# A change to a kernel

A Trainium2 kernel in raw Bass. Each change is traced through the code before it is run; then its result is given, and at the end why.

## The inputs

From the reference program:

~~~python
D_MODEL = 1024
BATCH = 1
SEQ = 128
DEPTH = 1
DEC_BATCH = 1
DEC_SEQ = 512
PAST_LEN = 128
GRID_W = 64
N_FOURIER_GROUPS = 4
FOURIER_GROUP_DIM = 128
D_FOURIER = N_FOURIER_GROUPS * FOURIER_GROUP_DIM
RWKV_HEAD_DIM = 64
D_RWKV = D_MODEL
N_RWKV_HEADS = D_RWKV // RWKV_HEAD_DIM
LORA_W = 64
LORA_A = 64
LORA_G = 128
N_DIR = 2
SHORT_CONV = 3
GN_EPS = 64e-5
N_EXPERTS = 16
CAPACITY_FACTOR = 2
D_EXPERT = 2048
LN_EPS = 1e-5
DEEPNORM_ALPHA = (2.0 * DEPTH) ** 0.25
DEEPNORM_BETA = (8.0 * DEPTH) ** -0.25
IN_WIDTHS = (D_FOURIER, 3 * D_RWKV, N_DIR * LORA_W, N_DIR * LORA_A, LORA_G, D_MODEL, D_MODEL)
D_IN = sum(IN_WIDTHS)
SPLIT_POINTS = tuple(sum(IN_WIDTHS[:i + 1]) for i in range(len(IN_WIDTHS) - 1))
kernel_name = "fnet_rwkv7_ec_moe_diffusion_step"
_drawn_inputs = setup_inputs
def setup_inputs(seed: int = 0) -> dict:
    key = jax.random.key(seed)
    ks = iter(jax.random.split(key, 40))
    nrm = lambda shape, s: jax.random.normal(next(ks), shape, jnp.float32) * s
    D, R, H, N, E, L = D_MODEL, D_RWKV, N_RWKV_HEADS, RWKV_HEAD_DIM, N_EXPERTS, DEPTH
    conv_center = jnp.zeros((SHORT_CONV, 1), jnp.float32).at[SHORT_CONV // 2].set(1.0)
    return {
        "x_prompt": nrm((BATCH, SEQ, D), 1.0),
        "x_sample": nrm((DEC_BATCH, DEC_SEQ, D), 1.0),
        "state_fwd": nrm((DEC_BATCH, L, H, N, N), 0.5),
        "state_bwd": nrm((DEC_BATCH, L, H, N, N), 0.5),
        "c": nrm((DEC_BATCH, D), 1.0),
        "c_ctx": nrm((D,), 1.0),
        "w_ada": nrm((L, D, 6 * D), 0.5 * D ** -0.5),
        "b_ada": nrm((L, 6 * D), 0.02),
        "w_in": nrm((L, D, D_IN), D ** -0.5),
        "conv_w": conv_center + nrm((L, SHORT_CONV, 3 * R), 0.2),
        "w_decay0": jax.random.uniform(next(ks), (L, N_DIR, R), jnp.float32, -6.0, -1.0),
        "w_decay_up": nrm((L, N_DIR, LORA_W, R), 0.1 * LORA_W ** -0.5),
        "a0": nrm((L, N_DIR, R), 0.1),
        "a_up": nrm((L, N_DIR, LORA_A, R), 0.1 * LORA_A ** -0.5),
        "g_up": nrm((L, LORA_G, R), LORA_G ** -0.5),
        "k_k": 0.85 + nrm((L, R), 0.05),
        "k_a": 1.0 + nrm((L, R), 0.05),
        "r_k": nrm((L, H, N), 0.1),
        "gn_g": 1.0 + nrm((L, R), 0.05),
        "gn_b": nrm((L, R), 0.02),
        "w_fo": nrm((L, D_FOURIER, D), D_FOURIER ** -0.5),
        "w_ro": nrm((L, R, D), R ** -0.5),
        "w_out": nrm((L, D, D), DEEPNORM_BETA * D ** -0.5),
        "ln1_g": 1.0 + nrm((L, D), 0.05),
        "ln1_b": nrm((L, D), 0.02),
        "w_router": nrm((L, D, E), D ** -0.5),
        "w_e1": nrm((L, E, D, D_EXPERT), D ** -0.5),
        "w_e3": nrm((L, E, D, D_EXPERT), D ** -0.5),
        "w_e2": nrm((L, E, D_EXPERT, D), DEEPNORM_BETA * D_EXPERT ** -0.5),
        "ln2_g": 1.0 + nrm((L, D), 0.05),
        "ln2_b": nrm((L, D), 0.02),
    }
def setup_inputs(seed=0):
    import zlib
    import numpy as np
    out = dict(_drawn_inputs(seed))
    spreads = {}
    factors = {'state_fwd': 8.0,
     'state_bwd': 8.0,
     'w_decay_up': 7.616,
     'gn_g': 27.6,
     'gn_b': 64.0,
     'ln1_b': 2.833,
     'ln2_b': 2.772}
    for name, (base, spread) in spreads.items():
        noise = np.random.default_rng([zlib.crc32(name.encode()), seed]).standard_normal(out[name].shape)
        drawn = base * np.exp(spread * noise) if base else spread * noise
        out[name] = __import__('jax').numpy.asarray(drawn.astype(out[name].dtype))
    for name, factor in factors.items():
        out[name] = (out[name] * factor).astype(out[name].dtype)
    return out
~~~

## The kernel

This version passes the check below. Parts that the changes do not touch are left out, as marked.

~~~python
from contextlib import ExitStack
import numpy as np
import concourse.bass as bass
from concourse import mybir
F32, F32R, BF16 = mybir.dt.float32, mybir.dt.float32r, mybir.dt.bfloat16
ALU = mybir.AluOpType
ACT = mybir.ActivationFunctionType
P = 128
DM = 1024
KD = DM // P
LAT, CTX = 512, 128
TOK = LAT + CTX
NT = TOK // P
CT = NT - 1
HD = 64
# ... lines 16 to 21 left out
CAP = CAP_L + CAP_C
FQ = 4
FW = DE // FQ
LEVELS = 7
DECAY = float(np.exp(-0.5))
# ... lines 27 to 31 left out
def shape_constants():
    c = {}
    c["ident"] = np.eye(P, dtype=np.float32)
    half = np.arange(P) // HD
# ... lines 36 to 46 stand in the diff
    c["reset"] = reset
    def dft(n):
        a = 2.0 * np.pi * ((np.arange(n)[:, None] * np.arange(n)[None, :]) % n) / n
        return np.cos(a) / np.sqrt(n), np.sin(a) / np.sqrt(n)
    cc, sc = dft(P)
    c["dft_ch"] = np.concatenate([cc, sc], 1).astype(np.float32)
    cl, sl = dft(LAT)
    c["dft_lat"] = np.stack([cl, -sl]).astype(np.float32)
    cx, sx = dft(CTX)
    c["dft_ctx"] = np.concatenate([cx, -sx], 1).astype(np.float32)
    c["iota_slot"] = np.tile(np.arange(1, CAP + 1, dtype=np.float32), (P, 1))
# ... lines 58 to 60 left out
def front_phase(nc, d, ident, x, hT, lora):
    CW, CP, NR = 256, 4, 6
    RW = CP * CW
    NL = 3 * P
    with ExitStack() as ctx:
        sb = lambda n, s: ctx.enter_context(nc.sbuf_tensor(n, s, F32))
        sem = lambda n: ctx.enter_context(nc.semaphore(n))
# ... lines 68 to 77 left out
        wide = [ctx.enter_context(nc.psum_tensor(f"ps_in{j}", [P, 1024], F32)) for j in range(4)]
# ... lines 79 to 86 left out
        s_z, s_zs, s_f, s_fs, s_fo = sem("s_dft1_mm"), sem("s_dft1_sb"), sem("s_dft2_mm"), sem("s_dft2_sb"), sem("s_dft_out")
# ... lines 88 to 90 left out
        def _(sp):
# ... lines 92 to 96 left out
            for t in range(NT):
                src = d["x_sample"][0, t * P:(t + 1) * P, :] if t < CT else d["x_prompt"][0]
# ... lines 99 to 125 left out
        def modulated(eng, k):
            for c0, c1, j in ((0, LAT, 0), (LAT, TOK, 1)):
                src, dst = wide[k % 3][:, c0:c1], hT[:, k, c0:c1]
                if k % 2 == 0:
                    ins = eng.tensor_scalar(dst, src, modT[:, 1, k, j:j + 1], modT[:, 0, k, j:j + 1], ALU.mult, ALU.add)
                else:
                    ins = eng.activation(dst, src, ACT.Identity, scale=modT[:, 1, k, j:j + 1], bias=modT[:, 0, k, j:j + 1])
            return ins
        @block.vector
        def _(v):
# ... lines 136 to 140 left out
            def biased(r):
                v.wait_ge(s_mm, r + 1)
                for c in range(CP):
                    rows = slice(32 * c, 32 * c + 2)
                    dst = head[:, r, c * CW:(c + 1) * CW] if r < 2 else mod[rows, r, :]
                    ins = v.tensor_tensor(dst, ps_mod[rows, 0:CW], bias[rows, r, :], ALU.add)
# ... lines 147 to 166 left out
        def _(pe):
# ... lines 168 to 218 left out
            for g in range(FG):
                if g >= 1:
                    pe.wait_ge(s_zs, g)
# ... lines 222 to 224 left out
                last.then_inc(s_z, 1)
                pe.wait_ge(s_zs, g + 1)
# ... lines 227 to 238 left out
        def _(act):
# ... lines 240 to 245 left out
            for n, f in enumerate((ACT.Tanh, ACT.Copy, ACT.Sigmoid)):
# ... lines 247 to 249 left out
            for g in range(FG):
                act.wait_ge(s_z, g + 1)
                if g >= 2:
                    act.wait_ge(s_f, g - 1)
                act.activation(z[:, g % 2, 0:CT, :], wide[0][:, :].rearrange("p (t n) -> p t n", t=CT), ACT.Copy)
                act.activation(z[:, g % 2, CT, :], wide[1][:, 0:2 * P], ACT.Copy)
                act.drain().then_inc(s_zs, 1)
# ... lines 257 to 278 stand in the diff
        sb = lambda n, s, dt=F32: ctx.enter_context(nc.sbuf_tensor(n, s, dt))
# ... lines 280 to 286 stand in the diff
        r, k, v_, kk = sb("r_T", [P, TOK]), sb("k_T", [P, TOK]), sb("v_T", [P, TOK]), sb("kk_T", [P, TOK])
        bonus = [sb(f"bonus{n}", [P, TOK]) for n in range(2)]
# ... lines 289 to 291 left out
        AR = [[sb(f"AR{m}{n}", [P, NT, 2, P]) for n in range(2)] for m in range(2)]
        K = [sb(f"K{n}", [P, TOK]) for n in range(2)]
        B = [sb(f"B{n}", [P, TOK]) for n in range(2)]
        Kt = [[sb(f"Kt{m}{n}", [P, NT, P]) for n in range(2)] for m in range(2)]
        Bt = [[sb(f"Bt{m}{n}", [P, NT, P]) for n in range(2)] for m in range(2)]
        Vt = [sb(f"Vt{m}", [P, NT, P]) for m in range(2)]
        half, eT = sb("half_total", [P, 2, NT]), [sb(f"exp_total{m}", [P, 2, 2, NT]) for m in range(2)]
# ... lines 299 to 306 stand in the diff
        state_out = sb("state_out", [P, 2, P])
        F = [ctx.enter_context(nc.psum_tensor(f"ps_scan{n}", [P, 1024], F32)) for n in range(4)]
        bank = lambda n: F[n // 2][:, n % 2 * 512:(n % 2 + 1) * 512]
        b_z, b_dt, b_dtt = (lambda s: bank(2 * s)), (lambda s: bank(2 * s + 1)), (lambda s: bank(4 + s))
# ... lines 311 to 316 stand in the diff
        s_const, s_masks, s_parps, s_clear = sem("s_scan_const"), sem("s_masks"), sem("s_par_ps"), sem("s_states_clear")
        s_wr, s_wup, s_wg, s_stin = [sem("s_w_rkv0"), sem("s_w_rkv1")], sem("s_w_up"), sem("s_w_g"), sem("s_state_in")
        s_turn, s_kk = sem("s_turn"), sem("s_kk")
        s_cur, s_job, s_free = sem("s_par_cur"), sem("s_front_mm"), sem("s_front_read")
        s_mid, s_sig, s_sq, s_rt = sem("s_conv_mid"), sem("s_sigmoids"), sem("s_k_squared"), sem("s_norm_root")
        s_conv, s_G, s_e, s_eu, s_kb, s_bon = (sem("s_conv"), sem("s_G"), sem("s_exp"), sem("s_exp_used"), sem("s_kb"),
# ... lines 323 to 329 stand in the diff
                                                 sem("s_u_sb"), sem("s_state_mm"), sem("s_state_next"))
# ... lines 331 to 334 left out
            sem("s_var_eps"), sem("s_std"), sem("s_yg"), sem("s_yg_out"))
# ... lines 336 to 344 stand in the diff
        def tiles(eng, body):
# ... lines 346 to 351 left out
        def _(sp):
            for name, tile, r0, n in rows:
                a = d[name]
                if name == "r_k":
                    src = a[0].rearrange("(j h) n -> j (h n)", h=2)
                elif len(a.shape) == 3:
                    src = a[0].rearrange("t (j p) -> (t j) p", p=P)
                else:
                    src = a.rearrange("a (j p) -> (a j) p", p=P)
                sp.dma_start(par_rows[r0:r0 + n, tile, :], src).then_inc(s_const, 16)
            sp.dma_start(headones[:, :], d["headones"]).then_inc(s_const, 16)
            sp.dma_start(causal_f, d["causal"]).then_inc(s_const, 16)
            sp.dma_start(levels_f, d["levels"]).then_inc(s_const, 16)
            sp.dma_start(reset[:, :], d["reset"]).then_inc(s_const, 16)
            def await_(signal, value):
                sp.wait_ge(signal, value)
                sp.sem_inc(s_turn, 1)
            def load_rkv(i, n):
                sp.dma_start(w_rkv[n % 2][:, :, :], w_in[:, :, bass.ds(COL_RKV + n * DM + i * P, P)]).then_inc(s_wr[n % 2], 16)
            def loads(i, first=False):
# ... lines 372 to 379 left out
                for dr, src in enumerate((d["state_fwd"], d["state_bwd"])):
                    for h in range(2):
                        sp.dma_start(state_in[dr][h * HD:(h + 1) * HD, h * HD:(h + 1) * HD],
                                     src[0, 0].rearrange("h a b -> (h a) b")[bass.ds(i * P + h * HD, HD), :]).then_inc(s_stin, 16)
# ... lines 384 to 388 left out
            def store_states(i):
                await_(s_sos, i + 1)
                for dr, dst in enumerate((d["new_state_fwd"], d["new_state_bwd"])):
                    for h in range(2):
                        sp.dma_start(dst[0, 0].rearrange("h a b -> (h a) b")[bass.ds(i * P + h * HD, HD), :],
                                     state_out[h * HD:(h + 1) * HD, dr, h * HD:(h + 1) * HD]).then_inc(s_sout, 16)
            def store_tile(i):
                await_(s_yg, i + 1)
                sp.dma_start(d["yg"][:, bass.ds(i, 1), :].rearrange("p a n -> p (a n)"), yg).then_inc(s_ygo, 16)
# ... lines 398 to 425 left out
        def _(g_):
# ... lines 427 to 446 stand in the diff
                m_off(0)
# ... lines 448 to 454 stand in the diff
            chunks = lambda t: t.rearrange("p (t n) -> p t n", t=NT)
            ps = F[3][:, 0:TOK]
            def front(n, i, m):
                c = cur[m]
                done = lambda j: act.wait_ge(s_job, NJ * i + JOBS.index(j) + 1)
                if n in (J_R, J_K, J_V):
# ... lines 461 to 463 left out
                    act.activation((r, k, v_)[n][:, :], ps, ACT.Copy, scale=c[:, C_CONV1 + n:C_CONV1 + n + 1]).then_inc(s_mid, 1)
# ... lines 465 to 476 left out
                if n == J_VT:
                    done(n)
                    act.activation(Vt[m][:, :, :], chunks(ps), ACT.Copy).then_inc(s_free, 1)
                if n == J_ST:
                    done(n)
                    act.activation(S[m][0][:, :], ps[:, 0:P], ACT.Copy)
                    act.activation(S[m][1][:, :], ps[:, P:2 * P], ACT.Copy).then_inc(s_free, 1)
                if n in (J_KT0, J_BT0, J_KT1, J_BT1):
                    done(n)
                    dst = {J_KT0: Kt[m][0], J_BT0: Bt[m][0], J_KT1: Kt[m][1], J_BT1: Bt[m][1]}[n]
                    act.activation(dst[:, :, :], chunks(ps), ACT.Copy).then_inc(s_free, 1)
                for at, dr, which in ((J_RATE1, 0, (0, 1)), (J_VT, 0, (2,)), (J_BT0, 1, (0, 1)), (J_NONE1, 1, (2,))):
# ... lines 489 to 495 left out
                    for q in which:
                        src, scale = exps[q]
                        e = 3 * dr + q
                        if e == 1:
                            act.wait_ge(s_kk, i + 1)
                        if e >= 2:
                            act.wait_ge(s_eu, 6 * i + e - 1)
                        act.activation((e1, e2)[e % 2][:, :], src[:, :], ACT.Exp, scale=scale).then_inc(s_e, 1)
            def norm(n, i):
# ... lines 505 to 510 left out
                if n == 2:
                    act.wait_ge(s_g, i + 1)
                    act.activation(e1[:, :], ps, ACT.Copy).then_inc(s_gs, 1)
            def part(i, n, kind):
                for dr in range(2):
                    c = latent(dr, n) if n < CT else CT
                    if kind == "X":
                        act.wait_ge(s_x, i * 2 * NT + 2 * n + dr + 1)
                        act.activation(Xs[dr][:, :], b_chain(dr)[:, 0:P], ACT.Copy).then_inc(s_xs, 1)
                    if kind == "U":
                        act.wait_ge(s_u, i * 2 * NT + 2 * n + dr + 1)
                        act.activation(U(dr, c), b_chain(dr)[:, P:2 * P], ACT.Copy).then_inc(s_us, 1)
            def body(i, m, first, last):
# ... lines 524 to 542 stand in the diff
                part(i, CT, "X")
                part(i, CT, "U")
                act.wait_ge(s_y, i + 1)
                act.activation(y, F[0][:, 0:TOK], ACT.Copy).then_inc(s_ys, 1)
                act.wait_ge(s_so, i + 1)
                act.wait_ge(s_sout, 64 * i + 64)
                act.activation(state_out[:, :, :], bank(5)[:, 0:2 * P].rearrange("p (e n) -> p e n", e=2), ACT.Copy).then_inc(s_sos, 1)
            for n in range(17):
                front(n, 0, 0)
            tiles(act, body)
            for n in range(NG):
                norm(n, KD - 1)
        @block.tensor
        def _(pe):
# ... lines 557 to 560 left out
            def front(n, i, m):
                if n not in JOBS:
                    return
                pe.wait_ge(s_free, NJ * i + JOBS.index(n) + 1)
                if n in (J_R, J_K, J_V):
                    pe.wait_ge(s_wr[n % 2], (32 * i + (16, 16, 32)[n]) if n % 2 == 0 else 16 * i + 16)
                    for c0, c1 in wide:
                        for kt in range(KD):
                            last = pe.matmul(F[3][:, c0:c1], w_rkv[n % 2][:, kt, :], hT[:, kt, c0:c1], start=(kt == 0), stop=(kt == KD - 1))
                if n in (J_DEC0, J_DEC1, J_RATE0, J_RATE1):
                    w, x = (w_dec, lora[0]) if n in (J_DEC0, J_DEC1) else (w_rate, lora[1])
                    a = LORA * (n in (J_DEC1, J_RATE1))
                    pe.wait_ge(s_wup, 32 * i + 32)
                    for c0, c1 in wide:
                        last = pe.matmul(F[3][:, c0:c1], w[a:a + LORA, :], x[a:a + LORA, c0:c1], start=True, stop=True)
                if n == J_NORM:
                    pe.wait_ge(s_sq, i + 1)
                    for c0, c1 in wide:
                        last = pe.matmul(F[3][:, c0:c1], headones[:, :], e2[:, c0:c1], start=True, stop=True)
                if n == J_ST:
                    pe.wait_ge(s_stin, 64 * i + 64)
                    for dr in range(2):
                        last = pe.transpose(F[3][:, dr * P:(dr + 1) * P], state_in[dr][:, :], ident[:, :])
                if n in (J_VT, J_KT0, J_BT0, J_KT1, J_BT1):
                    src = {J_VT: v_, J_KT0: K[0], J_BT0: B[0], J_KT1: K[1], J_BT1: B[1]}[n]
                    if n != J_VT:
                        pe.wait_ge(s_kb, 2 * i + 1 + (n in (J_KT1, J_BT1)))
                    for t in range(NT):
                        last = pe.transpose(F[3][:, t * P:(t + 1) * P], src[:, t * P:(t + 1) * P], ident[:, :])
                if n == J_BONUS:
                    pe.wait_ge(s_bon, i + 1)
                    for c0, c1 in wide:
                        last = pe.matmul(F[3][:, c0:c1], headones[:, :], bonus[m][:, c0:c1], start=True, stop=True)
                last.then_inc(s_job, 1)
            def norm(n, i, fronts):
                if n == 0:
                    pe.wait_ge(s_free, NJ * fronts + 1)
# ... lines 598 to 613 left out
            def pair_products(i, m, n):
                g = ORDER[n]
                for dr in range(2):
                    for h in range(2):
                        p = NPROB * n + 2 * dr + h
                        hs = slice(h * HD, (h + 1) * HD)
# ... lines 620 to 663 stand in the diff
                    p0 = NPROB * POS[c] + 2 * dr
                    X, Ups, Sps = [b_chain(dr)[:, a * P:(a + 1) * P] for a in range(3)]
                    if kind == "X":
                        if c != CT:
                            pe.wait_ge(s_sp, i * 2 * CT + 2 * n + dr + 1)
                        for h in range(2):
                            cs = slice(h * HD, (h + 1) * HD)
                            last = pe.matmul(X[:, cs], NRR[:, p0 + h, 0, :], Vt[m][:, c, cs], start=(c == CT or h == 0), stop=(c == CT),
                                             skip_group_check=True)
                        if c != CT:
                            last = pe.matmul(X, AR[m][dr][:, c, 0, :], Sp(dr, c), start=False, stop=True, skip_group_check=True)
# ... lines 675 to 697 left out
            def body(i, m, first, last):
# ... lines 699 to 701 left out
                for n in range(NG):
                    pair_products(i, m, n)
                    if not first:
                        norm(n, i - 1, i + 1)
                pe.wait_ge(s_am, i * NG * NPROB + NG * NPROB)
# ... lines 707 to 730 stand in the diff
                part(i, m, CT, "S")
                output(m, 2)
# ... lines 733 to 735 left out
                for dr in range(2):
                    last_ = pe.transpose(bank(5)[:, dr * P:(dr + 1) * P], Sctx[dr][:, :], ident[:, :])
                last_.then_inc(s_so, 1)
            pe.wait_ge(s_masks, 1)
            for n in range(17):
                front(n, 0, 0)
            tiles(pe, body)
            for n in range(NG):
                norm(n, KD - 1, KD)
        @block.vector
        def _(v):
            chunks = lambda t: t[:, :].rearrange("p (t n) -> p t n", t=NT)
            ps = F[3]
            v.wait_ge(s_parps, 1)
# ... lines 750 to 755 stand in the diff
            v.sem_inc(s_ygo, 16)
            v.sem_inc(s_free, 1)
            def decays(i, dr, half_):
                if half_ == 0:
# ... lines 760 to 762 left out
                    v.tensor_tensor_scan(G[:, :], reset[:, :], sg[dr][:, :], 0.0, ALU.mult, ALU.add)
# ... lines 764 to 781 left out
            def operands(i, m, dr, which):
                for n in which:
                    e = (e1, e2)[(3 * dr + n) % 2]
                    v.wait_ge(s_e, 6 * i + 3 * dr + n + 1)
                    if n == 0:
                        ins = v.tensor_tensor(AR[m][dr][:, :, 1, :], chunks(r), chunks(e), ALU.mult)
                    elif n == 1:
                        ins = v.scalar_tensor_tensor(AR[m][dr][:, :, 0, :], chunks(kk), -1.0, chunks(e), ALU.mult, ALU.mult)
                    else:
                        v.tensor_tensor(K[dr][:, :], K[dr][:, :], e[:, :], ALU.mult)
                        ins = v.tensor_tensor(B[dr][:, :], rate[dr][:, :], e[:, :], ALU.mult)
                    ins.then_inc(s_eu, 1)
                if which[-1] == 2:
                    v.drain().then_inc(s_kb, 1)
            def front(n, i, m):
                if n in (J_R, J_K, J_V):
# ... lines 798 to 807 left out
                    for c0, c1 in wide:
                        ins = v.scalar_tensor_tensor(dst[:, c0:c1 - 1], ps[:, c0 + 1:c1], cur[m][:, C_CONV2 + n:C_CONV2 + n + 1],
# ... lines 810 to 846 left out
            def norm(n, i, m):
# ... lines 848 to 850 left out
                if n == 1:
                    v.wait_ge(s_var, i + 1)
                    v.tensor_scalar(e2[:, :], ps[:, 0:TOK], GN_EPS, None, ALU.add).then_inc(s_vare, 1)
                if n == 2:
# ... lines 855 to 861 left out
                    v.tensor_tensor(y, y, bonus[m][:, :], ALU.add)
                if n == 3:
                    v.drain()
                    v.wait_ge(s_gs, i + 1)
                    v.tensor_tensor(yg, y, e1[:, :], ALU.mult).then_inc(s_yg, 1)
            def masks(i, n):
                g = ORDER[n]
                for dr in range(2):
                    for h in range(2):
                        p = NPROB * n + 2 * dr + h
# ... lines 872 to 885 stand in the diff
                v.tensor_scalar(Sdec[dr][:, :], S[m][dr][:, :], eT[m][:, dr, 1, c:c + 1], None, ALU.mult)
            def state(i, m, n):
                for dr in range(2):
# ... lines 889 to 891 left out
                    for h in range(2):
                        hs = slice(h * HD, (h + 1) * HD)
                        src, e = b_chain(dr)[hs, 2 * P + h * HD:2 * P + (h + 1) * HD], eT[m][hs, dr, 0, c:c + 1]
                        if c == CT:
                            ins = v.tensor_scalar(Sctx[dr][hs, hs], src, e, None, ALU.mult)
                        else:
                            v.scalar_tensor_tensor(S[m][dr][hs, hs], src, e, Sdec[dr][hs, hs], ALU.mult, ALU.add)
                    if c == CT:
                        ins.then_inc(s_s, 1)
# ... lines 901 to 903 left out
            def body(i, m, first, last):
# ... lines 905 to 938 stand in the diff
            tiles(v, body)
            for n in range(NG):
                norm(n, KD - 1, 1)
def merge_phase(nc, d, ident, hT, x1, h2, affT, posT):
    G1, SH2, SC2 = 2 * DM, 3 * DM, 4 * DM
    with ExitStack() as ctx:
        sb = lambda n, s: ctx.enter_context(nc.sbuf_tensor(n, s, F32))
        sem = lambda n: ctx.enter_context(nc.semaphore(n))
# ... lines 947 to 975 left out
        def _(sp):
# ... lines 977 to 985 left out
            for t in range(NT):
                src = d["x_sample"][0, t * P:(t + 1) * P, :] if t < CT else d["x_prompt"][0]
# ... lines 988 to 1003 left out
        def _(act):
# ... lines 1005 to 1023 left out
        def _(pe):
# ... lines 1025 to 1066 left out
        def _(v):
# ... lines 1068 to 1136 left out
def expert_phase(nc, d, ident, affT, posT):
    NST, FK, NR = 2 * FQ, FW // P, NE // 2
    W1, W3, W2 = range(3)
    with ExitStack() as ctx:
        sb = lambda n, s, dt=F32: ctx.enter_context(nc.sbuf_tensor(n, s, dt))
        sem = lambda n: ctx.enter_context(nc.semaphore(n))
# ... lines 1143 to 1156 left out
        hs = [sb(f"hidden{j}", [CAP, FW]) for j in range(2)]
# ... lines 1158 to 1162 left out
        psG = ctx.enter_context(nc.psum_tensor("ps_gather", [P, 512], F32))
# ... lines 1164 to 1166 left out
        s_cst, s_turn, s_fetch = sem("s_moe_const"), sem("s_load_turn"), sem("s_fetch_turn")
# ... lines 1168 to 1175 left out
        KH = KD // 2
        def rounds(eng, body):
# ... lines 1178 to 1407 left out
def combine_phase(nc, d):
    G2 = 5 * DM
    ML, MC = NE * CAP_L // P, NE * CAP_C // P
    MT, PER = MC + ML, P // CAP_C
    ROWS = [CT] + list(range(CT))
    with ExitStack() as ctx:
        sb = lambda n, s, dt=F32: ctx.enter_context(nc.sbuf_tensor(n, s, dt))
        sem = lambda n: ctx.enter_context(nc.semaphore(n))
# ... lines 1416 to 1423 left out
        s_t, s_iota = [sem(f"s_ye_tiles{m}") for m in range(MT // 2)], sem("s_iota")
# ... lines 1425 to 1522 left out
    sb = lambda ctx, n, s: ctx.enter_context(nc.sbuf_tensor(n, s, F32))
    with ExitStack() as whole:
        ident = sb(whole, "ident_sb", [P, P])
# ... lines 1526 to 1558 left out
    d["yg"] = nc.dram_tensor("ygT_scratch", (P, KD, TOK), F32).ap()
# ... lines 1560 to 1565 left out
~~~

## The check

Each version is built for the chip and then run in the instruction-level simulator with its race detector on. The run must end, and the outputs must be finite and agree with the reference within bounds. A version can fail by a data race, a semaphore race, a deadlock, NaN or inf, wrong values, a read of memory that it has not written, or a refusal by the build. The simulator fills memory that was never written with NaN and refuses most reads of bytes that still belong to an earlier tile.

## Change 1, to the kernel above

~~~diff
--- before.py
+++ after.py
@@ -36,11 +36,12 @@
     c["headones"] = (half[:, None] == half[None, :]).astype(np.float32)
     s, t = np.arange(P)[:, None], np.arange(P)[None, :]
     c["causal"] = np.stack([np.stack([s < t, s <= t], 1), np.stack([s > t, s >= t], 1)], 1).astype(np.float32)
-    lev = np.zeros((P, 2, LEVELS, P), np.float32)
-    for n in range(LEVELS):
+    lev = np.zeros((P, LEVELS - 1, 2, HD), np.float32)
+    quarter = (np.arange(P)[:, None] // HD) * HD + np.arange(HD)[None, :]
+    for n in range(LEVELS - 1):
         b = 1 << n
         m = (s // (2 * b) == t // (2 * b)) & ((s // b) % 2 == 1) & ((t // b) % 2 == 0)
-        lev[:, 0, n], lev[:, 1, n] = m, m.T
+        lev[:, n, 0], lev[:, n, 1] = np.take_along_axis(m, quarter, 1), np.take_along_axis(m.T, quarter, 1)
     c["levels"] = lev
     reset = np.ones((P, TOK), np.float32)
     reset[:, ::P] = 0.0
@@ -257,22 +258,23 @@
 def scan_phase(nc, d, ident, hT, lora, spare):
     NG, NPROB = NT, 4
     ORDER = [0, 3, 1, 2, 4]
-    PAIRS = ((0, 3), (1, 2), (4,))
-    SLOT = {0: 0, 3: 1, 1: 0, 2: 1, 4: 0}
     POS = {g: n for n, g in enumerate(ORDER)}
-    rounds = [(gs, l) for gs in PAIRS for l in range(1, LEVELS)]
-    ROUNDS = len(rounds)
-    steps = [(g, l) for gs, l in rounds for g in gs]
-    NS = len(steps)
-    ND = sum(l < LEVELS - 1 for _, l in steps)
-    dcount = np.cumsum([l < LEVELS - 1 for _, l in steps]).tolist()
+    GROUPS, CHUNKS, SLOT = ((0, 2), (2, 4), (4, 5)), (slice(0, 4, 3), slice(1, 3, 1), slice(4, 5, 1)), (0, 1, 0)
+    TOP = LEVELS - 1
+    rounds = [((0, 1), l) for l in range(1, LEVELS)] + [((2,), l) for l in range(1, LEVELS)]
+    steps = [(b, l) for bs, l in rounds for b in bs]
+    NS, NGR = len(steps), len(GROUPS)
+    ND = sum(l < TOP for _, l in steps)
+    dcount = np.cumsum([l < TOP for _, l in steps]).tolist()
     slot_before = {n: max([m for m in range(n) if SLOT[steps[m][0]] == SLOT[steps[n][0]]], default=None) for n in range(NS)}
-    first_step = [sum(len(gs) for gs, _ in rounds[:r]) for r in range(ROUNDS)]
+    first_step = [sum(len(bs) for bs, _ in rounds[:r]) for r in range(len(rounds))]
+    HALVES = (slice(0, HD), slice(HD, P))
+    fronts = lambda rd: ((2 * rd,), (2 * rd + 1,)) if rd < TOP else ((rd + TOP,) if rd + TOP < 17 else (), ())
     (J_R, J_K, J_V, J_DEC0, J_NORM, J_DEC1, J_RATE0, J_RATE1, J_VT, J_ST, J_KT0, J_BT0, J_NONE0, J_NONE1, J_KT1, J_BT1,
      J_BONUS) = range(17)
     JOBS = [n for n in range(17) if n not in (J_NONE0, J_NONE1)]
     NJ = len(JOBS)
-    CH0 = 2 * (LEVELS - 1)
+    CH0 = TOP
     parts = [(n // 3, "XUS"[n % 3]) for n in range(3 * CT - 1)]
     latent = lambda dr, n: n if dr == 0 else CT - 1 - n
     with ExitStack() as ctx:
@@ -280,7 +282,8 @@
         sem = lambda n: ctx.enter_context(nc.semaphore(n))
         par, cur = sb("par", [P, NPAR, KD]), [sb(f"par_cur{n}", [P, NPAR]) for n in range(2)]
         headones, headmean = sb("headones_sb", [P, P]), sb("headmean_sb", [P, P])
-        causal, levels = sb("causal_sb", [P, 2, 2, P], BF16), sb("levels_sb", [P, 2, LEVELS, P], BF16)
+        causal, levels = sb("causal_sb", [P, 2, 2, P], BF16), sb("levels_sb", [P, TOP, 2, HD], BF16)
+        level0, eye = sb("level0_sb", [P, 2, HD], BF16), sb("eye_sb", [P, HD])
         reset = sb("reset_sb", [P, TOK])
         w_rkv = [sb(f"w_rkv{n}", [P, KD, P]) for n in range(2)]
         w_dec, w_rate, w_g = sb("w_dec", [P, P]), sb("w_rate", [P, P]), sb("w_g", [P, P])
@@ -299,8 +302,10 @@
         NRR = sb("NRR", [P, NG * NPROB, 3, P])
         TT, M = [spare[:, n * NG * NPROB * P:(n + 1) * NG * NPROB * P].rearrange("p (g q n) -> p g q n", g=NG, q=NPROB)
                  for n in range(2)]
-        T, Z, Mo = sb("T", [P, 2, NPROB, P]), sb("Z", [P, 2, NPROB, P]), sb("Mo", [P, 2, NPROB, P])
-        y, yg = [t[:, :, :, :].rearrange("p s q n -> p (s q n)")[:, 0:TOK] for t in (T, Z)]
+        T, Z, Mo = [sb(n, [P, 2, 2, NPROB, HD]) for n in ("T", "Z", "Mo")]
+        TD = sb("TT_diag", [P, NG, NPROB, HD])
+        y, yg = [t[:, :, :, :, :].rearrange("p s c q n -> p (s c q n)")[:, 0:TOK] for t in (T, Z)]
+        Mq = M.rearrange("p g q n -> p g (q n)")[:, :, 0:3 * 2 * HD].rearrange("p g (e h n) -> p g e h n", e=3, h=2)
         state_in = [sb(f"state_in{n}", [P, P]) for n in range(2)]
         S = [[sb(f"S{m}{n}", [P, P]) for n in range(2)] for m in range(2)]
         Sctx, Sdec, Xs = [[sb(f"{x}{n}", [P, P]) for n in range(2)] for x in ("Sctx", "Sdec", "Xs")]
@@ -311,6 +316,8 @@
         b_pair = lambda p: bank((0, 2, 1, 3)[p % 4])
         b_m = lambda h: bank(4 + h)
         b_chain = lambda dr: bank(2 + dr)
+        wide_of = lambda t, b: t[:, SLOT[b], 0:GROUPS[b][1] - GROUPS[b][0], :, :]
+        ps_of = lambda bk, b, n=NPROB: bk[:, 0:(GROUPS[b][1] - GROUPS[b][0]) * n * HD].rearrange("p (c q n) -> p c q n", q=n, n=HD)
         U = lambda dr, c: M[:, c, 2 * dr, :]
         Sp = lambda dr, c: M[:, c, 2 * dr + 1, :]
         wide = ((0, LAT), (LAT, TOK))
@@ -323,7 +330,7 @@
                                                sem("s_bonus_in"))
         s_front = sem("s_front_done")
         s_a, s_am, s_m, s_ms = sem("s_pair_mm"), sem("s_pair_sb"), sem("s_m_mm"), sem("s_m_sb")
-        s_tt0, s_ti, s_mo = sem("s_tt_start"), sem("s_t_start"), sem("s_m_off")
+        s_tt0, s_ti, s_mo, s_full = sem("s_tt_start"), sem("s_t_start"), sem("s_m_off"), sem("s_tt_full")
         s_z, s_zs, s_dtt, s_dt, s_tt, s_t = (sem("s_z_mm"), sem("s_z_sb"), sem("s_dtt_mm"), sem("s_dt_mm"), sem("s_tt"),
                                              sem("s_t"))
         s_sp, s_x, s_xs, s_u, s_us, s_sn, s_s = (sem("s_state_scaled"), sem("s_x_mm"), sem("s_x_sb"), sem("s_u_mm"),
@@ -336,9 +343,9 @@
         block = ctx.enter_context(nc.Block())
         rows = [("conv_w", 0, 0, 72), ("w_decay0", 1, 0, 16), ("a0", 1, 16, 16), ("k_k", 1, 32, 8), ("k_a", 1, 40, 8),
                 ("r_k", 1, 48, 8), ("gn_g", 1, 56, 8), ("gn_b", 1, 64, 8)]
-        par_rows = Z[:, 0, 0:2, :]
+        par_rows = Z[:, 0, :, :, :].rearrange("p c q n -> p (c q n)")[:, 0:2 * P].rearrange("p (a n) -> p a n", a=2)
         stage = NRR[:, :, :, :].rearrange("p a b n -> p (a b n)")
-        levels_f = stage[:, 0:2 * LEVELS * P].rearrange("p (e l n) -> p e l n", e=2, l=LEVELS)
+        levels_f = stage[:, 0:2 * TOP * HD].rearrange("p (l e n) -> p l e n", e=2, l=TOP)
         causal_f = stage[:, 2 * LEVELS * P:2 * LEVELS * P + 4 * P].rearrange("p (e l n) -> p e l n", e=2, l=2)
         w_in = d["w_in"][0].rearrange("(k p) n -> p k n", p=P)
         N_CONST = len(rows) + 4
@@ -427,20 +434,21 @@
             for dr in range(2):
                 g_.memset(state_in[dr][:, :], 0.0)
                 g_.memset(Sctx[dr][:, :], 0.0)
+            g_.memset(TT[:, :, :, :], 0.0)
             g_.drain().then_inc(s_clear, 1)
             g_.wait_ge(s_masks, 1)
             def body(i, m, first, last):
                 def tt_start(n):
-                    g = ORDER[n]
                     g_.wait_ge(s_am, (i * NG + n + 1) * NPROB)
-                    g_.tensor_tensor(TT[:, g, :, :], TT[:, g, :, :], ident[:, :].unsqueeze(1).broadcast_to([P, NPROB, P]), ALU.add).then_inc(s_tt0, 1)
+                    g_.tensor_tensor(TD[:, n, :, :], TD[:, n, :, :], eye[:, :].unsqueeze(1).broadcast_to([P, NPROB, HD]), ALU.add).then_inc(s_tt0, 1)
                 def m_off(n):
-                    g, l = steps[n]
-                    g_.wait_ge(s_ms, i * NG + POS[g] + 1)
+                    b, l = steps[n]
+                    g_.wait_ge(s_ms, i * NG + GROUPS[b][1])
                     if slot_before[n] is not None:
                         g_.wait_ge(s_z, i * NS + slot_before[n] + 1)
-                    for h in range(2):
-                        ins = g_.tensor_tensor(Mo[:, SLOT[g], h::2, :], M[:, g, h::2, :], levels[:, :, l, :], ALU.mult)
+                    for c, p in enumerate(range(*GROUPS[b])):
+                        ins = g_.tensor_tensor(Mo[:, SLOT[b], c, :, :].rearrange("p (e h) n -> p e h n", e=2), Mq[:, ORDER[p], 0:2, :, :],
+                                               levels[:, l, :, :].unsqueeze(2).broadcast_to([P, 2, 2, HD]), ALU.mult)
                     ins.then_inc(s_mo, 1)
                 for n in range(NG - 1):
                     tt_start(n)
@@ -448,7 +456,8 @@
                 m_off(1)
                 tt_start(NG - 1)
                 for n in range(2, NS):
-                    m_off(n)
+                    if steps[n][1] < TOP:
+                        m_off(n)
             tiles(g_, body)
         @block.scalar
         def _(act):
@@ -524,19 +533,30 @@
                 for n, g in enumerate(ORDER):
                     act.wait_ge(s_m, i * NG + n + 1)
                     for h in range(2):
-                        ins = act.activation(M[:, g, h::2, :], b_m(h)[:, 0:2 * P].rearrange("p (e n) -> p e n", e=2), ACT.Copy)
+                        ins = act.activation(Mq[:, g, :, h, :], b_m(h)[:, 0:3 * HD].rearrange("p (e n) -> p e n", e=3), ACT.Copy)
                     ins.then_inc(s_ms, 1)
                     if not first:
                         norm(n, i - 1)
-                for rd, (gs, l) in enumerate(rounds):
-                    for a, g in enumerate(gs):
+                for rd, (bs, l) in enumerate(rounds):
+                    for a, b in enumerate(bs):
                         n = first_step[rd] + a
                         act.wait_ge(s_z, i * NS + n + 1)
                         if n < 2:
                             act.wait_ge(s_ygo, 16 * i + 16)
-                        act.activation(Z[:, SLOT[g], :, :], b_z(SLOT[g]).rearrange("p (q n) -> p q n", q=NPROB), ACT.Copy).then_inc(s_zs, 1)
-                    if not last and rd < 17:
-                        front(rd, i + 1, 1 - m)
+                        nq = NPROB if l < TOP else 2
+                        act.activation(wide_of(Z, b)[:, :, 0:nq, :], ps_of(b_z(SLOT[b]), b, nq), ACT.Copy).then_inc(s_zs, 1)
+                    if not last:
+                        for n in fronts(rd)[0]:
+                            front(n, i + 1, 1 - m)
+                    if l == TOP:
+                        for a, b in enumerate(bs):
+                            act.wait_ge(s_dtt, i * NS + first_step[rd] + a + 1)
+                            for dr, hs in enumerate(HALVES):
+                                ins = act.activation(TT[hs, CHUNKS[b], 2 * dr:2 * dr + 2, HALVES[1 - dr]], ps_of(b_dtt(SLOT[b]), b, 2)[hs], ACT.Copy)
+                            ins.then_inc(s_full, 1)
+                    if not last:
+                        for n in fronts(rd)[1]:
+                            front(n, i + 1, 1 - m)
                     for q in (2 * (rd - CH0), 2 * (rd - CH0) + 1):
                         if 0 <= q < len(parts):
                             part(i, *parts[q])
@@ -620,44 +640,74 @@
                         out = b_pair(p)
                         if p >= 4:
                             pe.wait_ge(s_am, i * NG * NPROB + p - 3)
-                        rhs = AR[m][dr][hs, g, :, :]
-                        pe.matmul(out[:, 0:2 * P], K[dr][hs, g * P:(g + 1) * P], rhs, start=True, stop=True)
-                        pe.matmul(out[:, 2 * P:4 * P], B[dr][hs, g * P:(g + 1) * P], rhs, start=True, stop=True).then_inc(s_a, 1)
+                        pe.matmul(out[:, 0:2 * P], K[dr][hs, g * P:(g + 1) * P], AR[m][dr][hs, g, :, :], start=True, stop=True)
+                        pe.matmul(out[:, 2 * P:3 * P], B[dr][hs, g * P:(g + 1) * P], AR[m][dr][hs, g, 1, :], start=True, stop=True).then_inc(s_a, 1)
                 if n >= 1:
                     pe.wait_ge(s_ms, i * NG + n)
+                    pe.wait_ge(s_am, (i * NG + n) * NPROB)
+                at = lambda x: slice(g * P + x * HD, g * P + (x + 1) * HD)
                 for dr in range(2):
-                    for h in range(2):
-                        hs = slice(h * HD, (h + 1) * HD)
-                        last = pe.matmul(b_m(h)[:, dr * P:(dr + 1) * P], AR[m][dr][hs, g, 0, :],
-                                         B[dr][hs, g * P:(g + 1) * P], start=True, stop=True)
+                    for x, xs in enumerate(HALVES):
+                        for h, hs in enumerate(HALVES):
+                            pe.matmul(b_m(h)[xs, dr * HD:(dr + 1) * HD], AR[m][dr][hs, g, 0, xs], B[dr][hs, at(x)], start=True, stop=True)
+                    for h, hs in enumerate(HALVES):
+                        pe.matmul(b_m(h)[HALVES[1 - dr], 2 * HD:3 * HD], AR[m][dr][hs, g, 0, HALVES[1 - dr]], B[dr][hs, at(dr)], start=True, stop=True)
+                for dr in range(2):
+                    for x, xs in enumerate(HALVES):
+                        for h, hs in enumerate(HALVES):
+                            last = pe.matmul(b_m(h)[xs, (3 + dr) * HD:(4 + dr) * HD], B[dr][hs, at(x)], AR[m][dr][hs, g, 0, xs], start=True, stop=True)
                 last.then_inc(s_m, 1)
             def z_step(i, n):
-                g, l = steps[n]
-                s = SLOT[g]
-                pe.wait_ge(s_mo, i * NS + n + 1)
+                b, l = steps[n]
+                s = SLOT[b]
+                if l < TOP:
+                    pe.wait_ge(s_mo, i * ND + dcount[n])
                 if l == 1:
-                    pe.wait_ge(s_tt0, i * NG + POS[g] + 1)
+                    pe.wait_ge(s_tt0, i * NG + GROUPS[b][1])
+                else:
+                    pe.wait_ge(s_tt, i * ND + dcount[slot_before[n]])
                 if slot_before[n] is not None:
-                    pe.wait_ge(s_tt, i * NS + slot_before[n] + 1)
                     pe.wait_ge(s_zs, i * NS + slot_before[n] + 1)
-                for q in range(NPROB):
-                    last = pe.matmul(b_z(s)[:, q * P:(q + 1) * P], Mo[:, s, q, :], TT[:, g, q, :], start=True, stop=True)
+                for c, p in enumerate(range(*GROUPS[b])):
+                    if l < TOP:
+                        for q in range(NPROB):
+                            for hs in HALVES:
+                                last = pe.matmul(ps_of(b_z(s), b)[hs, c, q, :], Mo[hs, s, c, q, :], TD[hs, p, q, :], start=True, stop=True)
+                    else:
+                        g = ORDER[p]
+                        for h in range(2):
+                            for dr, hs in enumerate(HALVES):
+                                os_ = HALVES[1 - dr]
+                                last = pe.matmul(ps_of(b_z(s), b, 2)[hs, c, h, :], Mq[os_, g, 2, h, :], TT[os_, g, 2 * dr + h, os_], start=True, stop=True)
                 last.then_inc(s_z, 1)
             def t_step(i, n):
-                g, l = steps[n]
-                s = SLOT[g]
+                b, l = steps[n]
+                s = SLOT[b]
                 pe.wait_ge(s_zs, i * NS + n + 1)
-                if slot_before[n] is not None:
+                if l == 1:
+                    pe.wait_ge(s_ti, i * NGR + b + 1)
+                    if b == 2:
+                        pe.wait_ge(s_full, i * NGR + 1)
+                else:
                     pe.wait_ge(s_t, i * ND + dcount[slot_before[n]])
-                if l == 1:
-                    pe.wait_ge(s_ti, i * NG + POS[g] + 1)
-                for q in range(NPROB):
-                    last = pe.matmul(b_dtt(s)[:, q * P:(q + 1) * P], T[:, s, q, :], Z[:, s, q, :], start=True, stop=True)
+                nc_ = GROUPS[b][1] - GROUPS[b][0]
+                if l == TOP:
+                    for c in range(nc_):
+                        for h in range(2):
+                            for dr, hs in enumerate(HALVES):
+                                last = pe.matmul(ps_of(b_dtt(s), b, 2)[hs, c, h, :], T[hs, s, c, 2 * dr + h, :], wide_of(Z, b)[hs, c, h, :], start=True, stop=True)
+                    last.then_inc(s_dtt, 1)
+                    return
+                for c in range(nc_):
+                    for q in range(NPROB):
+                        for hs in HALVES:
+                            last = pe.matmul(ps_of(b_dtt(s), b)[hs, c, q, :], T[hs, s, c, q, :], Z[hs, s, c, q, :], start=True, stop=True)
                 last.then_inc(s_dtt, 1)
-                if l < LEVELS - 1:
+                for c in range(nc_):
                     for q in range(NPROB):
-                        last = pe.matmul(b_dt(s)[:, q * P:(q + 1) * P], Z[:, s, q, :], T[:, s, q, :], start=True, stop=True)
-                    last.then_inc(s_dt, 1)
+                        for hs in HALVES:
+                            last = pe.matmul(ps_of(b_dt(s), b)[hs, c, q, :], Z[hs, s, c, q, :], T[hs, s, c, q, :], start=True, stop=True)
+                last.then_inc(s_dt, 1)
             def part(i, m, n, kind):
                 for dr in range(2):
                     c = latent(dr, n) if n < CT else CT
@@ -707,24 +757,28 @@
                 pe.wait_ge(s_ms, i * NG + NG)
                 if not first:
                     pe.wait_ge(s_gs, i)
-                for rd, (gs, l) in enumerate(rounds):
-                    here = range(first_step[rd], first_step[rd] + len(gs))
+                for rd, (bs, l) in enumerate(rounds):
+                    here = range(first_step[rd], first_step[rd] + len(bs))
                     q = 2 * (rd - CH0)
                     for n in here:
                         z_step(i, n)
-                    if not last and rd < 17:
-                        front(rd, i + 1, 1 - m)
+                    if not last:
+                        for n in fronts(rd)[0]:
+                            front(n, i + 1, 1 - m)
                     if 0 <= q < len(parts):
                         if q == 0:
-                            pe.wait_ge(s_tt, i * NS + first_step[CH0])
+                            pe.wait_ge(s_full, i * NGR + 2)
                         part(i, m, *parts[q])
                     for n in here:
                         t_step(i, n)
+                    if not last:
+                        for n in fronts(rd)[1]:
+                            front(n, i + 1, 1 - m)
                     if 0 <= q + 1 < len(parts):
                         part(i, m, *parts[q + 1])
                 pe.wait_ge(s_us, i * 2 * NT + 2 * CT)
                 part(i, m, CT, "X")
-                pe.wait_ge(s_tt, i * NS + NS)
+                pe.wait_ge(s_full, i * NGR + NGR)
                 output(m, 0)
                 part(i, m, CT, "U")
                 output(m, 1)
@@ -750,6 +804,9 @@
             v.tensor_copy(par[:, :, :], F[0][:, 0:144].rearrange("p (n j) -> p n j", j=KD))
             v.tensor_scalar(headmean[:, :], headones[:, :], 1.0 / HD, None, ALU.mult)
             v.tensor_copy(levels[:, :, :, :], levels_f)
+            for dr in range(2):
+                v.tensor_copy(level0[:, dr, :], levels_f[:, 0, 1 - dr, :])
+            v.tensor_tensor(eye[:, :], ident[:, 0:HD], ident[:, HD:P], ALU.add)
             v.tensor_copy(causal[:, :, :, :], causal_f)
             v.drain().then_inc(s_masks, 1)
             v.sem_inc(s_sout, 64)
@@ -872,14 +929,21 @@
                         src = b_pair(p)
                         v.wait_ge(s_a, i * NG * NPROB + p + 1)
                         v.tensor_tensor(NRR[:, p, 0:2, :], src[:, 0:2 * P].rearrange("p (a n) -> p a n", a=2), causal[:, dr, :, :], ALU.mult)
-                        v.tensor_tensor(NRR[:, p, 2, :], src[:, 3 * P:4 * P], causal[:, dr, 1, :], ALU.mult)
-                        v.tensor_tensor(TT[:, g, 2 * dr + h, :], src[:, 2 * P:3 * P], levels[:, 1 - dr, 0, :], ALU.mult).then_inc(s_am, 1)
-            def t_start(g):
-                s = SLOT[g]
+                        ins = v.tensor_tensor(NRR[:, p, 2, :], src[:, 2 * P:3 * P], causal[:, dr, 1, :], ALU.mult)
+                        if 2 * dr + h < NPROB - 1:
+                            ins.then_inc(s_am, 1)
+                v.wait_ge(s_m, i * NG + n + 1)
                 for h in range(2):
-                    v.tensor_tensor(T[:, s, h::2, :], M[:, g, h::2, :], levels[:, :, 0, :], ALU.mult)
-                v.drain()
-                v.tensor_tensor(T[:, s, :, :], T[:, s, :, :], ident[:, :].unsqueeze(1).broadcast_to([P, NPROB, P]), ALU.add).then_inc(s_ti, 1)
+                    ins = v.tensor_tensor(TD[:, n, h::2, :], b_m(h)[:, 3 * HD:5 * HD].rearrange("p (e n) -> p e n", e=2), level0[:, :, :], ALU.mult)
+                ins.then_inc(s_am, 1)
+            def t_start(b):
+                out = wide_of(T, b)
+                for c, p in enumerate(range(*GROUPS[b])):
+                    v.tensor_tensor(out[:, c, :, :].rearrange("p (e h) n -> p e h n", e=2), Mq[:, ORDER[p], 0:2, :, :],
+                                    levels[:, 0, :, :].unsqueeze(2).broadcast_to([P, 2, 2, HD]), ALU.mult)
+                v.drain()
+                flat = out.rearrange("p c q n -> p (c q) n")
+                v.tensor_tensor(flat, flat, eye[:, :].unsqueeze(1).broadcast_to([P, (GROUPS[b][1] - GROUPS[b][0]) * NPROB, HD]), ALU.add).then_inc(s_ti, 1)
             def scaled_state(m, dr, n):
                 c = latent(dr, n)
                 v.tensor_scalar(Sp(dr, c), S[m][dr][:, :], eT[m][:, dr, 0, c:c + 1], None, ALU.mult).then_inc(s_sp, 1)
@@ -905,34 +969,44 @@
                 for n in range(NG):
                     if n == NG - 1:
                         v.drain()
-                        for g in ORDER[0:2]:
-                            v.wait_ge(s_ms, i * NG + POS[g] + 1)
-                            t_start(g)
+                        for b in range(2):
+                            v.wait_ge(s_ms, i * NG + GROUPS[b][1])
+                            t_start(b)
                     masks(i, n)
                     if not first:
                         norm(n, i - 1, 1 - m)
                 v.wait_ge(s_ms, i * NG + NG)
-                for rd, (gs, l) in enumerate(rounds):
+                for rd, (bs, l) in enumerate(rounds):
                     q = 2 * (rd - CH0)
                     if 0 <= q < len(parts) and parts[q][1] == "S":
                         state(i, m, parts[q][0])
-                    for a, g in enumerate(gs):
+                    if not last:
+                        for n in fronts(rd)[0]:
+                            front(n, i + 1, 1 - m)
+                    for a, b in enumerate(bs):
                         n = first_step[rd] + a
-                        s = SLOT[g]
+                        s, here = SLOT[b], slice(*GROUPS[b])
                         v.wait_ge(s_dtt, i * NS + n + 1)
-                        v.tensor_tensor(TT[:, g, :, :], TT[:, g, :, :], b_dtt(s).rearrange("p (q n) -> p q n", q=NPROB), ALU.add).then_inc(s_tt, 1)
-                        if l < LEVELS - 1:
+                        if l < TOP - 1:
+                            v.tensor_tensor(TD[:, here, :, :], TD[:, here, :, :], ps_of(b_dtt(s), b), ALU.add).then_inc(s_tt, 1)
+                        if l == TOP - 1:
+                            for hs in HALVES:
+                                ins = v.tensor_tensor(TT[hs, CHUNKS[b], :, hs], TD[hs, here, :, :], ps_of(b_dtt(s), b)[hs], ALU.add)
+                            ins.then_inc(s_tt, 1)
+                        if l < TOP:
                             v.wait_ge(s_dt, i * ND + dcount[n])
-                            v.tensor_tensor(T[:, s, :, :], T[:, s, :, :], b_dt(s).rearrange("p (q n) -> p q n", q=NPROB), ALU.add).then_inc(s_t, 1)
-                        if l == LEVELS - 1 and POS[g] + 2 < NG:
-                            t_start(ORDER[POS[g] + 2])
+                            v.tensor_tensor(wide_of(T, b), wide_of(T, b), ps_of(b_dt(s), b), ALU.add).then_inc(s_t, 1)
+                        if l == TOP and b == 0:
+                            t_start(2)
+                    if not last:
+                        for n in fronts(rd)[1]:
+                            front(n, i + 1, 1 - m)
                     if rd == CH0 - 1:
+                        v.wait_ge(s_z, i * NS + first_step[CH0])
                         for dr in range(2):
                             scaled_state(m, dr, 0)
                     if 0 <= q + 1 < len(parts) and parts[q + 1][1] == "S":
                         state(i, m, parts[q + 1][0])
-                    if not last and rd < 17:
-                        front(rd, i + 1, 1 - m)
                 state(i, m, CT)
             for n in range(17):
                 front(n, 0, 0)
~~~

### Trace

1. The hunks, in order.
 - Constants: `levels` becomes (128, 6, 2, 64), holding diagonal quarters only.
 - Plan: 18 steps over groups 0, 1, 2 with chunks (0,3), (1,2), (4). There are 12 rounds, `CH0` = 6, `ND` = 15, and two fronts per round while rd < 6.
 - SBUF: adds `level0`, `eye`, `TD`; reshapes `T`, `Z`, `Mo`; adds the view `Mq` over `M`.
 - Views `wide_of` and `ps_of`; semaphore `s_full`; `par_rows` and `levels_f` re-viewed.
 - GpSimd: memset of `TT`, `tt_start` on `TD`, `m_off` only for l < 6.
 - ScalarE: three 64-column pieces from `b_m`, half-width Z at the top level, and a copy of `b_dtt` into `TT`.
 - TensorE: 64x64 products, five pieces per `b_m(h)`, new waits.
 - VectorE: `level0`/`eye` setup, `TD` from `b_m`, group `t_start`, updates, two fronts, a wait on `s_z`.

2. Constants. `quarter` picks columns 0..63 for rows 0..63 and 64..127 for the rest. Levels 0..5 have blocks of at most 64, so nothing is lost. `levels_f` uses `(l e n)`, the array's order, in 768 columns. `causal_f` still starts at column 1792, so the two do not overlap. `level0[:, dr]` takes e = 1-dr, the transposed mask. `eye` adds the two halves of `ident`, giving a 64-wide identity in each half. The drain before `s_masks` covers both, and GpSimd waits on `s_masks` before using `eye`.

3. `par_rows` and aliases. `Z[:, 0]` flattens to 512 columns, of which 256 are used. `T` and `Z` keep 1024 columns, so `y` and `yg` still cover 0:640. Z's first two writes still wait `s_ygo`. The y write follows `s_y`, which PE raises after its last read of T. VectorE's last T update (n = 16) was already awaited through `s_t` at step 17.

4. Are all bytes of `b_m(h)` that get read also written? Pieces 0 and 1 take both `xs` halves. Piece 2 takes partitions 64:128 for dr = 0 and 0:64 for dr = 1. Pieces 3 and 4 take both halves. ScalarE reads 0:192 and VectorE reads 192:320, so every byte has a writer. Each product is a lone start=True group, so clearing bits harms no sum. Inner h alternates row tile and bank together, so different row tiles never meet in one of these banks.

5. Counts of `s_am`. Each chunk adds 3 on NRR writes and 1 on the last TD write, total 4. PE at p = 7 waits `s_am` >= 4, which needs `s_m` >= 1, raised after chunk 0. No cycle. At n = 4, `t_start(1)` waits `s_ms` >= 4; ScalarE gives it from PE's n = 3, whose own waits are `s_ms` 3 and `s_am` 12, both earlier. Before reusing `b_m`, PE waits on both readers.

6. Can the two readers of `b_m` meet? ScalarE does `act.wait_ge(s_m, i * NG + n + 1)` and reads `b_m(0)`, then `b_m(1)`. VectorE does `v.wait_ge(s_m, i * NG + n + 1)` and reads the same two banks at other columns. Nothing orders them. The Trainium skill's PSUM page says two engines reading one bank and quadrant at once raise a collision on the chip, reads against reads included. The bytes are disjoint and neither access writes, so a byte-based race rule sees nothing. Whether the simulator enforces read-against-read bank exclusion is not settled by printed lines. This stays open as the main risk.

7. Steps. n = 0..11 alternate b = 0, 1 over l = 1..6; n = 12..17 are b = 2. `dcount` is 1..10, 10, 10, 11..15, 15. z_step(2) waits `s_tt` 1, z_step(10) waits 9, z_step(17) waits 15, and VectorE increments in that order. `s_mo` counts only l < 6, also 15. m_off(12) waits `s_z` >= 11, after z_step(8) read Mo slot 0. z_step(12) waits `s_tt0` 5 and `s_zs` 11.

8. t_step(12) writes bank 4, last read by ScalarE's top copy for b = 0. `pe.wait_ge(s_full, i * NGR + 1)` closes that. `b_dt(0)` was last read at n = 8, and t_step(10) waited on it. T slot 0 is rewritten by `t_start(2)` after `s_dtt` of step 10, the last reader.

9. Algebra at the top, dr = 0. Mq piece 2 has rows 64:128 and columns 0:64. Z = M^T T22^T lands in partitions 0:64. T11^T Z gives (T22 M T11)^T, stored in `TT[0:64, ..., 64:128]`. dr = 1 mirrors it. The opposite quarter needs zero: the memset supplies it and no printed line writes it later. The memset's drain precedes `s_tt0`, which reaches VectorE and ScalarE through PE. `CHUNKS` 0,3 / 1,2 / 4 equals `ORDER`. Z reads two q entries on all partitions, all written.

10. M aliases. `U(1, c)` covers Mq piece 2 and `Sp(0, c)` covers piece 1. The first scaled states land in chunks 0 and 3 at rd = 5. `v.wait_ge(s_z, i * NS + first_step[CH0])` is 12, so both top z_steps have read M. PE's part 0 waits `s_full` 2, which also frees banks 2 and 3 for the chain. Chunk 4 is written by U only after `s_full` 3.

11. Order of fronts. Rounds 0..5 give 0..11, rounds 6..10 give 12..16, round 11 none. All three engines run z, front, t, front, and rounds 6..10 pair with the same parts as the former 12..16. At rd = 11 ScalarE waits `s_dtt` before part 10. PE's part 10 needs only the X copies of rd = 10 and then runs t_step(17), so no cycle. SP's load order is partly left out.

12. Row tiles in z_step and t_step: adjacent products use rows 0 and 64 in one bank but write partitions 0:64 and 64:128. By the measured rule these are separate quadrants. The top step crosses rows and columns, still separate outputs. The skill also quotes AWS's wider rule by bank, so a little risk remains.

13. Operands. No GpSimd access touches PSUM. Top copies keep the same partitions in and out. `TT[hs, CHUNKS[b], :, hs]` has three free dimensions. `t_start` drains between its dependent writes. Space grows by 5120 + 256 + 256 - 2048 = 3584 bytes per partition; the total cannot be formed.

14. Weighing. No printed wait, count, mask or alias fails. The riskiest new byte access, the scaled state over Mq, is closed by `v.wait_ge(s_z, i * NS + first_step[CH0])`. The unordered ScalarE and VectorE reads of one `b_m` bank come first among possible failures, as a bank conflict; tight space follows. The forecast is a pass, with that conflict as the alternative.

Verdict before the run: it passes the check (chance of passing: 70 in 100).

### Result

The version failed with a data race.

~~~text
PsumBankConflict: PSUM bank conflict (core 0): Activation READ(ps_scan2) and the earlier DVE READ(ps_scan2) both use PSUM bank 4, partitions 0-31, and nothing orders them: the earlier instruction is DVE instruction #102 and engine Activation is only synchronized with DVE instructions through #93.
Prior Instruction I-7448 : DVE TensorTensor wait:S[s_m_mm]>=1 out=[dt.float32@TT_diag_set:[[1280, 128], [128, 2], [1, 64]]] in=[dt.float32@ps_scan2_set+192:[[1024, 128], [1, 128]], dt.bfloat16@level0_sb_set:[[128, 128], [1, 128]]] op=AluOpType.mult 
Current Instruction I-1333 : ACT Activation wait:S[s_m_mm]>=1 out=[dt.float32@x1_set+2560:[[5120, 128], [128, 3], [1, 64]]] in=[dt.float32@ps_scan2_set:[[1024, 128], [1, 192]], 0, 1, 0] func=ActivationFunctionType.Copy 
~~~

## Trying a fix

Step 6 found it: both instructions carry only the wait s_m_mm >= 1, and ps_scan2 at bank 4 is `b_m(0)`, read at columns 0:192 by Activation and from 192 by DVE. VectorE must wait on `s_ms`, which follows ScalarE's reads of both banks.

~~~diff
--- before.py
+++ after.py
@@ -933,5 +933,5 @@
                         if 2 * dr + h < NPROB - 1:
                             ins.then_inc(s_am, 1)
-                v.wait_ge(s_m, i * NG + n + 1)
+                v.wait_ge(s_ms, i * NG + n + 1)
                 for h in range(2):
                     ins = v.tensor_tensor(TD[:, n, h::2, :], b_m(h)[:, 3 * HD:5 * HD].rearrange("p (e n) -> p e n", e=2), level0[:, :, :], ALU.mult)
~~~

`s_ms` rises once per chunk after both ScalarE reads, so VectorE follows them in `b_m(0)` and `b_m(1)`; TensorE already waits on both readers before the next write. The new risk is a cycle through `norm`, partly left out: VectorE finishes norm n-1 before it needs ScalarE's chunk n, so only a ScalarE wait on a later VectorE norm could deadlock. A conflict hidden in the later rounds remains possible, but a pass is more likely. Chance of passing: 80 in 100.

The patched version passed the check.

The pass confirms that ordering the two readers removes the conflict; it does not show a chip's result, since the patched version was not run on one. The patch cures the fault. It gives up the overlap of VectorE's `TD` masking with ScalarE's copies, and holds the read of `b_m(0)` until both banks are copied. TensorE's wait on `s_ms` before reusing `b_m` is now implied by its `s_am` wait. The forecast's remark on ScalarE's `norm` rests on left-out lines.

## Why change 1 failed

By the Trainium skill's PSUM page, two engines may not be in one bank and quadrant at once, reads included; the check enforces the same. Before the change ScalarE alone read `b_m(h)`, and VectorE masked `TT` out of the `b_pair` banks.

The page measured ScalarE reads against VectorE reads at disjoint columns: status 1004 and mostly wrong data. This kernel on a chip: not run.

The trace in hindsight. Step 6 found the exact pair and wrote "Nothing orders them." It then argued that "a byte-based race rule sees nothing" and left the matter open. The check lists a data race without limiting it to shared bytes, and the skill page cited in the same step says a read against a read collides whatever the columns.

The two printed `s_m` waits with equal values, on two engines and one bank, were enough to show the hazard that the page names. Step 14 then let the pass outweigh an access already shown to be unordered, and its "No printed wait, count, mask or alias fails" is false: VectorE's wait on `s_m` was too weak, and the patched version passed with that one line changed.

Step 5 checked that PE waits on both readers before rewriting the bank. That orders the writer, not the readers against each other. The space sum of 3584 bytes in step 13 recounts correctly.

To carry over. When a change lets a second engine read or write a PSUM bank that another engine already reads or writes, check that something orders the two accesses wherever they share a bank and quadrant. Disjoint columns and a shared wait on the producer do not.
